# A change to a kernel

A Trainium2 kernel in Tile. Each change is traced through the code before it is run; then its result is given, and at the end why.

## The inputs

From the reference program:

~~~python
D_MODEL = 1024
BATCH = 1
SEQ = 1024
DEPTH = 2
N_A_LAYERS = (DEPTH + 1) // 2
N_B_LAYERS = DEPTH // 2
DEEPNORM_ALPHA = (2.0 * DEPTH) ** 0.25
DEEPNORM_BETA = (8.0 * DEPTH) ** -0.25
LN_EPS = 1e-5
RMS_EPS = 1e-5
GLA_HEADS = 4
GLA_DK_TOTAL = D_MODEL // 2
GLA_DV_TOTAL = D_MODEL
GLA_DK = GLA_DK_TOTAL // GLA_HEADS
GLA_DV = GLA_DV_TOTAL // GLA_HEADS
GLA_GATE_RANK = 16
GLA_GATE_TAU = 16.0
GLA_CHUNK = 64
GLA_IN = 2 * GLA_DK_TOTAL + 2 * GLA_DV_TOTAL + GLA_GATE_RANK
SWA_GROUPS = ((128, 1), (512, 4), (2048, 16))
SWA_N_GROUPS = len(SWA_GROUPS)
SWA_HEAD_DIM = 128
SWA_Q_HEADS = 8
SWA_KV_HEADS = 2
SWA_REP = SWA_Q_HEADS // SWA_KV_HEADS
SWA_OUT = SWA_Q_HEADS * SWA_HEAD_DIM
SWA_Q_TOTAL = SWA_N_GROUPS * SWA_OUT
SWA_IN = SWA_Q_TOTAL + SWA_OUT
SWA_KV_HALF = SWA_N_GROUPS * SWA_KV_HEADS * SWA_HEAD_DIM
SWA_KV_TOTAL = 2 * SWA_KV_HALF
SWA_BLOCK = 128
ROPE_THETA = 10000.0
N_MIXERS = 2
RMS_EPS_2 = 1e-6
Q_BLOCK = 128
MAX_POS_OFFSET = 4096
DA_HEADS = 8
def setup_inputs(seed=0):
    out = dict(first_inputs(seed))
    for name, value in second_inputs(seed + 1).items():
        if name != "x":
            out[name + "_2"] = value
    return out
def setup_inputs(seed=0):
    import zlib
    import numpy as np
    out = dict(_drawn_inputs(seed))
    spreads = {}
    factors = {'gla_w_a2': 2.706,
     'gla_b_a2': 6.492,
     'gla_norm_g': 8.0,
     'norm_g0_2': 6.451,
     'lam_q1_2': 7.681,
     'lam_k1_2': 5.957,
     'lam_q2_2': 5.891,
     'lam_k2_2': 8.0,
     'subln_g_2': 6.041,
     'ada_b1_2': 5.0,
     'norm_g1_2': 8.0,
     'q_a_norm_g_2': 8.0,
     'kv_a_norm_g_2': 8.0,
     'final_norm_g_2': 2.965}
    for name, (base, spread) in spreads.items():
        noise = np.random.default_rng([zlib.crc32(name.encode()), seed]).standard_normal(out[name].shape)
        drawn = base * np.exp(spread * noise) if base else spread * noise
        out[name] = __import__('jax').numpy.asarray(drawn.astype(out[name].dtype))
    for name, factor in factors.items():
        out[name] = (out[name] * factor).astype(out[name].dtype)
    return out
~~~

## The kernel

This version passes the check below. Parts that the changes do not touch are left out, as marked.

~~~python
import math
from collections import deque
from contextlib import ExitStack
import numpy as _np
import concourse.bass as bass
from concourse import mybir
F32 = mybir.dt.float32
F32R = mybir.dt.float32r
U8 = mybir.dt.uint8
I32 = mybir.dt.int32
AF = mybir.ActivationFunctionType
OP = mybir.AluOpType
AX = mybir.AxisListType.X
PSUM = bass.MemoryType.PSUM
# ... lines 15 to 28 left out
class Fill:
    def __init__(self):
        self.units, self.cur, self.tag, self.done, self.credit = deque(), deque(), None, set(), 0.0
    def add(self, *units):
        self.units.extend(units)
    def step(self):
        if not self.cur:
            if not self.units:
# ... lines 37 to 45 stand in the diff
            self.done.add(self.tag)
        return cost
    def give(self, ns):
        self.credit += ns
        while self.credit > 0:
            c = self.step()
            if c is None:
                self.credit = 0.0
                return
            self.credit -= c
    def need(self, tag):
        while tag not in self.done:
            if self.step() is None:
                raise KeyError(tag)
# ... lines 60 to 65 stand in the diff
    def prep(self):
        if self.w is None:
            self.w = self._prep()
class Kern:
    def __init__(self, tc, A, out, stop):
        self.tc, self.nc, self.A, self.out, self.stop = tc, tc.nc, A, out, stop
    def dram(self, name, shape):
        return self.nc.dram_tensor(name, shape, F32).ap()
    def lo(self, eng, out, src, hi):
        eng.tensor_tensor(out, src, hi.bitcast(F32), op=OP.subtract)
    def mm3(self, ps, l, r, first, last):
        mm = self.nc.tensor.matmul
        mm(ps, l[0], r[0], start=first, stop=False)
        mm(ps, l[0], r[1], start=False, stop=False)
        mm(ps, l[1], r[0], start=False, stop=last)
    def wunit(self, src, kts=8, mean=None):
        nc, wp = self.nc, self.wp
        raw = wp.tile([128, kts, 128], F32, name="wraw", bufs=2)
# ... lines 84 to 86 left out
        hi = wp.tile([128, kts, 128], F32R, name="whi", bufs=2)
        lo = wp.tile([128, kts, 128], F32R, name="wlo", bufs=2)
# ... lines 89 to 91 left out
    def wwide(self, pool, src, bufs, kt=8):
        nc = self.nc
        hi = pool.tile([128, kt, 256], F32R, name="wvhi", bufs=bufs)
        lo = pool.tile([128, kt, 256], F32R, name="wvlo", bufs=bufs)
        st = min(kt, 2)
# ... lines 97 to 102 left out
    def u_t(self, tag, wfn, evac, x=None, kts=8, halves=(0, 1)):
        u = Unit(tag, wfn)
        ps = {}
        def piece(hf, kt):
            xh, xl = x or (self.xh, self.xl)
# ... lines 108 to 114 stand in the diff
            for kt in range(kts):
                u.pieces.append((lambda hf=hf, kt=kt: piece(hf, kt), 650))
        return u
    def u_v(self, tag, wfn, evac, sts=range(8), x=None, kts=8, sel=None):
        u = Unit(tag, wfn)
        ps = {}
        def piece(st, k0):
            xh, xl = x or (self.xh, self.xl)
            if k0 == 0:
# ... lines 124 to 132 stand in the diff
        for st in sts:
            for k0 in range(0, kts, 2):
                u.pieces.append((lambda st=st, k0=k0: piece(st, k0), 655))
        return u
    def u_gate(self, h, src, pool):
        def evac(hf, s, ps):
            z = pool.tile([128, 512], F32, name="zt", bufs=2)
            (self.nc.vector.tensor_copy if hf else self.nc.scalar.copy)(z, ps)
            self.nc.sync.dma_start(self.zd[h, :, s], z)
        return self.u_t(("g", h), lambda: self.wunit(src), evac)
    def vec(self, name, j=0, n=1):
        o = VOFF[name][0] + j
        return self.vecs[:, o:o + n]
    def build(self):
        tc, nc, A = self.tc, self.nc, self.A
        with ExitStack() as ctx:
            self.cp = cp = ctx.enter_context(tc.tile_pool(name="const", bufs=1))
            self.xp = ctx.enter_context(tc.tile_pool(name="xt", bufs=1))
# ... lines 151 to 158 stand in the diff
            self.ones_r = cp.tile([128, 128], F32R, name="ones_r")
            self.cv = cp.tile([128, 4], F32, name="cv")
            self.mods = cp.tile([128, 2, 24], F32, name="mods")
# ... lines 162 to 189 left out
    def gla(self):
        tc, nc, A = self.tc, self.nc, self.A
        V, S, G, T = nc.vector, nc.scalar, nc.gpsimd, nc.tensor
        with ExitStack() as ctx:
# ... lines 194 to 196 left out
            gp = early.enter_context(tc.tile_pool(name="gla1", bufs=1))
# ... lines 198 to 200 left out
            wa = gp.tile([128, 8, 128], F32R, name="wa")
            V.memset(wa.bitcast(F32), 0.0)
            S.copy(wa[:, :, 0:16], war)
            self.lo(V, wa[:, :, 32:48], war, wa[:, :, 0:16])
            for hf in range(2):
                for kt in range(8):
# ... lines 207 to 214 stand in the diff
            nc.sync.dma_start(wa2[0:16, :], A["gla_wa2"])
# ... lines 216 to 219 left out
            for li in range(7):
                G.tensor_copy(masks[:, li * 256:li * 256 + 256].rearrange("p (c i) -> p c i", i=64),
                              mraw[:, li:li + 1, :].to_broadcast([128, 4, 64]))
            alr = g0.tile([64, 1024], F32, name="alr")
            for hf in range(2):
# ... lines 225 to 236 stand in the diff
                return self.u_t(("q", h), lambda: self.wunit(A["gla_wq"][h]), lambda hf, s, ps: V.tensor_scalar(
                    qT[h][:, s], ps, 128.0 ** -0.5, None, op0=OP.mult))
            def u_k(h):
                kT[h] = gp.tile([128, 1024], F32, name="kT", bufs=2)
                return self.u_t(("k", h), lambda: self.wunit(A["gla_wk"][h]), lambda hf, s, ps: S.copy(kT[h][:, s], ps))
            def u_vv(h):
                v[h] = gp.tile([128, 8, 256], F32, name="v")
                return self.u_v(("v", h), lambda: self.wwide(gp, A["gla_wv"][h], 1),
                                lambda st, ps: (S.copy if st % 2 else V.tensor_copy)(v[h][:, st, :], ps))
            def u_g(h):
                return self.u_gate(h, A["gla_wg"][h], gp)
            fill.add(u_q(0), u_k(0))
            for h in range(4):
# ... lines 250 to 261 stand in the diff
        V, S, G, T = nc.vector, nc.scalar, nc.gpsimd, nc.tensor
# ... lines 263 to 266 left out
        for hf in range(2):
# ... lines 268 to 272 left out
        S.activation(ab, ab, AF.Exp, scale=-1.0)
        S.activation(ab, ab, AF.Ln, bias=self.one)
        V.tensor_tensor(la, la, ab, op=OP.subtract)
# ... lines 276 to 280 left out
        for hf in range(2):
# ... lines 282 to 319 left out
        S.activation(e, e, AF.Exp, scale=tau)
        kh = gp.tile([128, 1024], F32, name="ktl", bufs=2)
        V.tensor_tensor(kh, kT, e, op=OP.mult)
        e = gp.tile([128, 1024], F32, name="e", bufs=2)
        S.activation(e, b, AF.Exp, scale=tau)
        qh = gp.tile([128, 1024], F32, name="la")
        G.tensor_tensor(qh, qT, e, op=OP.mult)
# ... lines 327 to 331 left out
        for hf in range(2):
            pt = pp.tile([128, 4, 128], F32, name="ms")
# ... lines 334 to 337 left out
        st = None
        for hf in range(2):
# ... lines 340 to 345 left out
                    pu = pp.tile([128, 256], F32, name="ms")
# ... lines 347 to 352 left out
                    nst = gp.tile([128, 256], F32, name="st", bufs=2)
# ... lines 354 to 359 left out
            pr = pp.tile([128, 512], F32, name="ms")
# ... lines 361 to 368 left out
            rs = gp.tile([128, 512], F32, name="rs")
            S.activation(rs, pr, AF.Ln, bias=self.eps5, scale=1.0 / 256.0)
            S.activation(rs, rs, AF.Exp, scale=-0.5)
            for d in range(2):
                y = gp.tile([128, 512], F32, name="y", bufs=2)
# ... lines 374 to 401 stand in the diff
                part = gp.tile([128, 2], F32, name="part")
                for hf in range(2):
                    raw = gp.tile([128, 512], F32, name="xa", bufs=2)
                    nc.sync.dma_start(raw, A[("gla_won", "swa_won")[i]][kt, :, half(hf)])
# ... lines 406 to 412 stand in the diff
        V.tensor_tensor(lp, lam[:, 0:4:2, :], lam[:, 1:4:2, :], op=OP.mult)
        ls = gp.tile([128, 2], F32, name="ls")
        V.tensor_reduce(ls, lp, AX, OP.add)
        S.activation(ls, ls, AF.Exp)
# ... lines 417 to 425 left out
        for hf in range(2):
            s = half(hf)
            pi_ = gp.tile([128, 512], I32, name="xb")
            nc.sync.dma_start(pi_, A["positions"][:, s].to_broadcast([128, 512]))
            ang = gp.tile([128, 512], F32, name="xc")
            V.tensor_copy(ang, pi_)
            V.tensor_scalar(ang, ang, inv[:, 0:1], None, op0=OP.mult)
            for f in range(2):
                k = gp.tile([128, 512], F32, name="xb")
                r = gp.tile([128, 512], F32, name="xa", bufs=2)
# ... lines 436 to 445 left out
                else:
                    V.tensor_scalar(r, r, lim, -lim, op0=OP.min, op1=OP.max)
# ... lines 448 to 453 stand in the diff
        ctx = ExitStack()
        bx = ctx.enter_context(tc.tile_pool(name=name, bufs=2, side="right", reuse_waits="tile"))
        pp = ctx.enter_context(tc.tile_pool(name=name + "ps", bufs=2, space=PSUM, side="right", reuse_waits="tile"))
        octx = ExitStack()
        bo = octx.enter_context(tc.tile_pool(name=name + "o", bufs=2, side="right", reuse_waits="tile"))
        mm2 = octx.enter_context(tc.tile_pool(name=name + "mm", bufs=2, space=PSUM, side="right", reuse_waits="tile"))
# ... lines 460 to 471 left out
            rs = bx.tile([128, 512], F32, name="rs")
# ... lines 473 to 475 left out
        def finish(hf, X, pst, last):
# ... lines 477 to 480 left out
            if ln is not None:
                if mod is not None:
                    pst = pp.tile([128, 512], F32, name="stat")
                for c in range(8):
                    x = X[c]
                    V.tensor_tensor(x, x, rs, op=OP.mult)
# ... lines 487 to 494 stand in the diff
                if mod is None:
                    return
                rs = rstd(pst, self.eps6)
            for c in range(8):
                t = bx.tile([128, 512], F32, name="t")
                V.tensor_tensor(t, X[c], rs, op=OP.mult)
                if mod is None:
                    V.tensor_scalar(t, t, self.vec("final_g", c), None, op0=OP.mult)
# ... lines 503 to 510 stand in the diff
        for hf in range(2):
            s = half(hf)
            oh, ol = [], []
            for kt in range(8):
# ... lines 515 to 524 left out
                oh.append(a)
                ol.append(b)
            mu = None
# ... lines 528 to 535 stand in the diff
            pst = pp.tile([128, 512], F32, name="stat")
# ... lines 537 to 567 left out
        class Rest:
            pass
# ... lines 570 to 582 stand in the diff
        tc, nc, A = self.tc, self.nc, self.A
        V, S, G, T = nc.vector, nc.scalar, nc.gpsimd, nc.tensor
        RES = (1, 4, 8)
        SWAP = ((0, 64, 64), (64, 0, 64))
        scale = 128.0 ** -0.5
        with ExitStack() as ctx:
            sp = ctx.enter_context(tc.tile_pool(name="swa", bufs=1, reuse_waits="tile"))
            band = sp.tile([128, 3, 128], F32, name="band")
            nc.sync.dma_start(band, A["swa_band"])
            sel = sp.tile([128, 4, 128], F32, name="sel")
# ... lines 593 to 623 left out
            pp = ctx.enter_context(tc.tile_pool(name="swps", bufs=2, space=PSUM, reuse_waits="tile"))
            K, Q, P, ST, OO = {}, {}, {}, {}, {}
            C = ap.tile([128, 1024], F32, name="C")
            Sn = ap.tile([128, 1024], F32, name="Sn")
            nc.sync.dma_start(C, A["swa_cos"])
            nc.sync.dma_start(Sn, A["swa_sin"])
            def u_rope(tag, store, src, name, g, bufs):
                def prep():
                    store[tag] = ap.tile([128, 1024], F32, name=name, bufs=bufs)
                    return self.wunit(src)
                def evac(hf, s, ps):
                    t1, t2 = self.rope(ap, ps, C, Sn, s, SWAP)
                    if g == 0:
                        V.tensor_tensor(store[tag][:, s], t1, t2, op=OP.add)
                    else:
                        r = RES[g]
                        n = 512 // r
                        d = store[tag].rearrange("p (r i) -> p i r", r=r)[:, n * hf:n * hf + n, :]
                        V.tensor_tensor(d, t1.rearrange("p (i r) -> p i r", r=r), t2.rearrange("p (i r) -> p i r", r=r),
                                        op=OP.add)
                return self.u_t(tag, prep, evac)
# ... lines 645 to 653 left out
            def stat(h, g, st, b):
# ... lines 655 to 657 left out
                if g == 1:
                    return st1[:, b // 2, st, b % 2:b % 2 + 1]
                return st2[:, b, st:st + 1]
# ... lines 661 to 666 stand in the diff
                N3, st1, st2, nm = ST[h]
                lst, width = blocks[g]
                p = P[g] = ap.tile([128, width], F32, name=f"P{g}")
                q, k = Q[("q", h, g)], K[("k", kv, g)]
                for b2 in range(0, 8, 2):
                    sc = pp.tile([128, 2, 256], F32, name="sc")
# ... lines 673 to 713 left out
                D = ap.tile([128, 3, 8], F32, name="D")
# ... lines 715 to 743 left out
            def values(h, g, wts):
# ... lines 745 to 765 left out
                for b, prev, off, w_ in blocks[g][0]:
                    V.tensor_scalar(P[g][:, off:off + w_], P[g][:, off:off + w_], wts[g][:, b:b + 1], None, op0=OP.mult)
                    pt = pp.tile([128, 256], F32, name="pt", bufs=1)
                    for j in range(w_ // 128):
                        T.transpose(pt[:, j * 128:j * 128 + 128], P[g][:, off + j * 128:off + j * 128 + 128], self.ident)
                    PT = ap.tile([128, 256], F32, name="PT", bufs=3)
                    (V.tensor_copy if n % 2 else S.copy)(PT[:, :w_], pt[:, :w_])
                    n += 1
                    if prevs is not None:
                        flush()
                    prevs = (b, w_, PT)
# ... lines 777 to 793 stand in the diff
                    values(h, g, wts)
                    if g == 2:
                        for hf in range(2):
                            s = half(hf)
                            y = ap.tile([128, 512], F32, name="y", bufs=2)
                            (V.tensor_copy if hf else S.copy)(y, OO[h][hf])
# ... lines 800 to 805 stand in the diff
        Sn = p.tile([128, 1024], F32, name="Sn", bufs=1)
        self.nc.sync.dma_start(C, self.roped[0])
# ... lines 808 to 823 stand in the diff
        rows = (slice(0, 64), slice(64, 128))
        with ExitStack() as ctx:
            with tc.tile_pool(name="dav", bufs=1, reuse_waits="tile") as vp:
# ... lines 827 to 845 left out
            dp = ctx.enter_context(tc.tile_pool(name="da", bufs=1, reuse_waits="tile"))
            pp = ctx.enter_context(tc.tile_pool(name="daps", bufs=1, space=PSUM, reuse_waits="tile"))
# ... lines 848 to 850 left out
            QS, KH, KL, VH = {}, {}, {}, {}
            def u_q(h):
                def prep():
# ... lines 854 to 866 stand in the diff
                    KH[h] = [dp.tile([128, 1024], F32R, name=f"kh{c}", bufs=2) for c in range(2)]
                    KL[h] = dp.tile([128, 1024], F32R, name="kl", bufs=2)
                    return self.wunit(A["da_wk"][h])
                def evac(hf, s, ps):
                    t1, t2 = self.rope(dp, ps, C, Sn, s, self.SWAP64)
                    V.tensor_tensor(t1, t1, t2, op=OP.add)
                    for c in range(2):
                        a, b = rows[c], rows[1 - c]
                        S.copy(KH[h][c][a, s], t1[a])
                        V.tensor_copy(KH[h][c][b, s], t1[a])
                        self.lo(G, KL[h][a, s], t1[a], KH[h][c][a, s])
                return self.u_t(("k", h), prep, evac)
            def load_v(h):
                vr = dp.tile([128, 8, 128], F32, name="vr")
                nc.sync.dma_start(vr, self.vd[h // 2][:, :, (h % 2) * 128:(h % 2) * 128 + 128])
                vh = dp.tile([128, 8, 128], F32R, name="vh", bufs=2)
                vl = dp.tile([128, 8, 128], F32R, name="vl", bufs=2)
                S.copy(vh, vr)
# ... lines 885 to 895 stand in the diff
                po = pp.tile([128, 512], F32, name="po")
                o, pr = po[:, 0:256], po[:, 256:512]
                vh, vl = VH[h]
                PTh, PTl = PT.pop(qb)
                for j in range(8):
                    self.mm3(o, (vh[:, j, :], vl[:, j, :]), (PTh[:, j, :], PTl[:, j, :]), j == 0, j == 7)
                sq = dp.tile([128, 256], F32, name="sq", bufs=2)
                S.activation(sq, o, AF.Square)
# ... lines 904 to 921 stand in the diff
                    for c in range(2):
                        sc = pp.tile([128, 1024], F32, name="sc", bufs=2)
# ... lines 924 to 928 left out
                        p = dp.tile([128, 1024], F32, name="P", bufs=3)
                        S.activation(p, sc, AF.Exp, bias=dn[:, 2 + c:3 + c], accum_out=dn[:, c:c + 1])
                        P.append(p)
                    V.reciprocal(dn[:, 0:2], dn[:, 0:2])
                    V.tensor_tensor(dn[:, 1:2], dn[:, 1:2], self.nlam, op=OP.mult)
# ... lines 934 to 950 stand in the diff
        V, S, G, T = nc.vector, nc.scalar, nc.gpsimd, nc.tensor
        scale = 192.0 ** -0.5
        rows = (slice(0, 64), slice(64, 128))
        with ExitStack() as ctx:
            mp = ctx.enter_context(tc.tile_pool(name="mla", bufs=1, reuse_waits="tile"))
            ck = [mp.tile([128, 2, 1024], F32R, name=f"ck{i}") for i in range(2)]
            rot, qa, kp = [], [], []
            with tc.tile_pool(name="ml0", bufs=1, reuse_waits="tile") as p0:
# ... lines 959 to 961 left out
                    def prep():
                        if c not in w:
                            w[c] = self.wunit(A["mla_w"][first + c])
                        return w[c]
# ... lines 966 to 973 left out
                    ps = self.mmp.tile([128, 512], F32, name="mm")
# ... lines 975 to 991 left out
                    wr = self.wp.tile([128, 8, 128], F32, name="wraw", bufs=2)
                    nc.sync.dma_start(wr[:, :, 0:64], A["mla_wkp"])
                    nc.sync.dma_start(wr[:, :, 64:128], A["mla_wkp"])
                    wh = self.wp.tile([128, 8, 128], F32R, name="whi", bufs=2)
# ... lines 996 to 1019 left out
                mq = ctx.enter_context(tc.tile_pool(name="mlq", bufs=1, side="right", reuse_waits="tile"))
                rot += self.load_rope(mq)
                C, Sn = rot
                qa += [mq.tile([128, 3, 1024], F32R, name=f"qa{i}") for i in range(2)]
                kp += [mq.tile([128, 1024], F32R, name=f"kp{i}") for i in range(2)]
# ... lines 1025 to 1031 stand in the diff
                    S.copy(d[0][:, s], ps)
                    self.lo(V, d[1][:, s], ps, d[0][:, s])
# ... lines 1034 to 1040 stand in the diff
                    V.tensor_tensor(t1, t1, t2, op=OP.add)
                    for c in range(2):
# ... lines 1043 to 1075 stand in the diff
                    self.mm3(o, (vh[:, j, vc], vl[:, j, vc]), (PTh[:, j, :], PTl[:, j, :]), j == 0, j == 7)
# ... lines 1077 to 1090 stand in the diff
                    sc = pp.tile([128, 1024], F32, name="sc", bufs=2)
                    for hf in range(2):
                        s = half(hf)
                        T.matmul(sc[:, s], qp[c][:, qsl], kp[0][:, s], start=True, stop=False)
                        T.matmul(sc[:, s], qp[c][rows[c], qsl], kp[1][rows[c], s], start=False, stop=False)
                        self.mm3(sc[:, s], (qn[0][:, qsl], qn[1][:, qsl]), (kn[0][:, s], kn[1][:, s]), False, True)
# ... lines 1097 to 1119 stand in the diff
    return _np.ascontiguousarray(w.reshape(k // 128, 128, c // n, n).transpose(2, 1, 0, 3))
def _lay(i):
# ... lines 1122 to 1171 left out
    ms = []
# ... lines 1173 to 1195 left out
    A = {n: nc.dram_tensor("in_" + n, a.shape, mybir.dt.from_np(a.dtype), kind="ExternalInput").ap()
         for n, a in arrays.items()}
# ... lines 1198 to 1208 left out
~~~

## The check

Each version is built for the chip and then run in the instruction-level simulator with its race detector on. The run must end, and the outputs must be finite and agree with the reference within bounds. A version can fail by a data race, a semaphore race, a deadlock, NaN or inf, wrong values, a read of memory that it has not written, or a refusal by the build. The simulator fills memory that was never written with NaN and refuses most reads of bytes that still belong to an earlier tile. Tile gives a tile its slot at its first write; tiles of one tag take their slots in the order in which the code first writes them, while other ready work may be reordered; a deadlock over slots is found when the kernel is built. The race detector takes semaphore waits and drains, with what follows from them, as order. Queue order serves between TensorE's matmuls and transposes, except in the row-tile case below; on another engine it does not order a compute instruction's write after an earlier compute instruction's read, whatever the distance. It also counts as data races, when nothing orders them, two engines on one PSUM bank and 32-partition quadrant, reads included; two matmuls from different row tiles of one tiling mode into one bank and quadrant; and two Pool instructions in which different Q7 cores both read or both write the same 16 partitions, the cores being counted from each operand's start partition. A wait on an engine's compute instruction covers its earlier compute instructions. Most reads of SBUF or PSUM bytes last written under another tensor's name are refused, padding included.

## Change 1, to the kernel above

~~~diff
--- before.py
+++ after.py
@@ -37,9 +37,9 @@
                 return None
             u = self.units.popleft()
             u.prep()
-            if self.units:
-                self.units[0].prep()
             self.cur, self.tag = deque(u.pieces), u.tag
+        if self.units:
+            self.units[0].prep()
         f, cost = self.cur.popleft()
         f()
         if not self.cur:
@@ -60,6 +60,11 @@
     def drain(self):
         while self.step() is not None:
             pass
+class Parts:
+    def __init__(self, tiles, per):
+        self.tiles, self.per = tiles, per
+    def __call__(self, kt):
+        return self.tiles[kt // self.per][:, kt % self.per, :]
 class Unit:
     def __init__(self, tag, prep):
         self.tag, self._prep, self.w, self.pieces = tag, prep, None, []
@@ -108,7 +113,7 @@
             s = half(hf)
             if kt == 0:
                 ps[hf] = self.mmp.tile([128, 512], F32, name="mm")
-            self.mm3(ps[hf], (u.w[0][:, kt, :], u.w[1][:, kt, :]), (xh[:, kt, s], xl[:, kt, s]), kt == 0, kt == kts - 1)
+            self.mm3(ps[hf], (u.w[0][:, kt, :], u.w[1][:, kt, :]), (xh(kt)[:, s], xl(kt)[:, s]), kt == 0, kt == kts - 1)
             if kt == kts - 1:
                 evac(hf, s, ps[hf])
         for hf in halves:
@@ -124,9 +129,9 @@
                 ps[st] = self.mmp.tile([128, 256], F32, name="mm")
             for kt in (k0, k0 + 1):
                 if sel is None:
-                    pick = lambda t: t[:, kt, st * 128:st * 128 + 128]
+                    pick = lambda t: t(kt)[:, st * 128:st * 128 + 128]
                 else:
-                    pick = lambda t: sel(t[:, kt, :], st)
+                    pick = lambda t: sel(t(kt), st)
                 self.mm3(ps[st], (pick(xh), pick(xl)), (u.w[0][:, kt, :], u.w[1][:, kt, :]), kt == 0, kt == kts - 1)
             if k0 + 2 >= kts:
                 evac(st, ps[st])
@@ -151,8 +156,8 @@
             self.wp = ctx.enter_context(tc.tile_pool(name="w", bufs=2))
             self.mmp = ctx.enter_context(tc.tile_pool(name="mm", bufs=2, space=PSUM))
             ctx.enter_context(tc.manual_schedule(engines={mybir.EngineType.PE}))
-            self.xh = self.xp.tile([128, 8, 1024], F32R, name="xh")
-            self.xl = self.xp.tile([128, 8, 1024], F32R, name="xl")
+            self.xh, self.xl = (Parts([self.xp.tile([128, 4, 1024], F32R, name=f"{n}{i}") for i in range(2)], 4)
+                                for n in ("xh", "xl"))
             self.vecs = cp.tile([128, NVEC], F32, name="vecs")
             self.ident = cp.tile([128, 128], F32, name="ident")
             self.ones = cp.tile([128, 128], F32, name="ones")
@@ -207,8 +212,8 @@
                     s = half(hf)
                     raw = gp.tile([128, 512], F32, name="xraw", bufs=4)
                     nc.sync.dma_start(raw, A["xT"][kt, :, s])
-                    S.copy(self.xh[:, kt, s], raw)
-                    self.lo(V, self.xl[:, kt, s], raw, self.xh[:, kt, s])
+                    S.copy(self.xh(kt)[:, s], raw)
+                    self.lo(V, self.xl(kt)[:, s], raw, self.xh(kt)[:, s])
             nc.sync.dma_start(self.ident, A["ident"])
             wa2 = g0.tile([64, 512], F32, name="wa2")
             V.memset(wa2, 0.0)
@@ -225,12 +230,13 @@
                 s = half(hf)
                 ps = self.mmp.tile([128, 512], F32, name="mm")
                 for kt in range(8):
-                    T.matmul(ps, wa[:, kt, :], self.xh[:, kt, s], start=kt == 0, stop=False)
-                    T.matmul(ps, wa[:, kt, :], self.xl[:, kt, s], start=False, stop=kt == 7)
+                    T.matmul(ps, wa[:, kt, :], self.xh(kt)[:, s], start=kt == 0, stop=False)
+                    T.matmul(ps, wa[:, kt, :], self.xl(kt)[:, s], start=False, stop=kt == 7)
                 V.tensor_copy(alr[:, s], ps[:64])
             early.close()
             gp = ctx.enter_context(tc.tile_pool(name="gla", bufs=1, reuse_waits="tile"))
             fill = Fill()
+            self.sc = None
             qT, kT, v = {}, {}, {}
             def u_q(h):
                 qT[h] = gp.tile([128, 1024], F32, name="qT", bufs=2)
@@ -250,12 +256,14 @@
                 fill.need(("k", h))
                 fill.add(u_vv(h))
                 if h < 3:
-                    fill.add(u_q(h + 1), u_k(h + 1), u_g(h))
+                    ada = [self.u_ada(gp, pp, i // 6, i % 6) for i in range(4 * h, 4 * h + 4)]
+                    fill.add(ada[0], u_q(h + 1), ada[1], u_k(h + 1), ada[2], u_g(h), ada[3])
                 else:
                     fill.add(*[u_g(i) for i in range(3, 8)])
                 self.gla_core(gp, pp, fill, h, qT[h], kT[h], v[h], wa2, alr, masks)
-                if h < 3:
-                    self.extras(gp, pp, h)
+                if h == 2:
+                    fill.need(("ada", 1, 5))
+                    self.extras(gp)
             fill.drain()
     def gla_core(self, gp, pp, fill, h, qT, kT, v, wa2, alr, masks):
         nc = self.nc
@@ -374,28 +382,39 @@
                 V.scalar_tensor_tensor(y, o[d], self.vec("norm_g", 2 * h + d), rs, op0=OP.mult, op1=OP.mult)
                 nc.sync.dma_start(self.od[2 * h + d, :, s], y)
             fill.give(2500)
-    def extras(self, gp, pp, i):
+    def u_ada(self, gp, pp, i, t):
+        nc, A = self.nc, self.A
+        V, S, T = nc.vector, nc.scalar, nc.tensor
+        acc = {}
+        def prep():
+            if self.sc is None:
+                self.sc = gp.tile([128, 8], F32, name="sc")
+                S.activation(self.sc, self.vec("c", 0, 8), AF.Silu)
+            acc[0] = gp.tile([128, 512], F32, name="xb")
+            for kt in range(8):
+                raw = gp.tile([128, 512], F32, name="xa", bufs=2)
+                nc.sync.dma_start(raw, A[f"ada_w{i}"][kt, :, t * 512:t * 512 + 512])
+                if kt == 0:
+                    V.tensor_scalar(acc[0], raw, self.sc[:, 0:1], None, op0=OP.mult)
+                else:
+                    V.scalar_tensor_tensor(acc[0], raw, self.sc[:, kt:kt + 1], acc[0], op0=OP.mult, op1=OP.add)
+            return acc[0]
+        def piece():
+            pm = pp.tile([128, 512], F32, name="ms")
+            T.matmul(pm, self.ones, acc[0], start=True, stop=True)
+            d = gp.tile([128, 4, 128], F32, name="xc")
+            V.tensor_tensor(d, pm.rearrange("p (j n) -> p j n", n=128),
+                            self.ident[:, None, :].to_broadcast([128, 4, 128]), op=OP.mult)
+            col = gp.tile([128, 4], F32, name="col")
+            V.tensor_reduce(col, d, AX, OP.add)
+            V.tensor_tensor(self.mods[:, i, t * 4:t * 4 + 4], col, self.vec(f"ada_b{i}", t * 4, 4), op=OP.add)
+        u = Unit(("ada", i, t), prep)
+        u.pieces.append((piece, 858))
+        return u
+    def extras(self, gp):
         nc, A = self.nc, self.A
         V, S, G, T = nc.vector, nc.scalar, nc.gpsimd, nc.tensor
-        if i < 2:
-            sc = gp.tile([128, 8], F32, name="sc")
-            S.activation(sc, self.vec("c", 0, 8), AF.Silu)
-            for t in range(6):
-                acc = gp.tile([128, 512], F32, name="xb")
-                for kt in range(8):
-                    raw = gp.tile([128, 512], F32, name="xa", bufs=2)
-                    nc.sync.dma_start(raw, A[f"ada_w{i}"][kt, :, t * 512:t * 512 + 512])
-                    if kt == 0:
-                        V.tensor_scalar(acc, raw, sc[:, 0:1], None, op0=OP.mult)
-                    else:
-                        V.scalar_tensor_tensor(acc, raw, sc[:, kt:kt + 1], acc, op0=OP.mult, op1=OP.add)
-                pm = pp.tile([128, 512], F32, name="ms")
-                T.matmul(pm, self.ones, acc, start=True, stop=True)
-                V.tensor_tensor(acc.rearrange("p (j n) -> p j n", n=128), pm.rearrange("p (j n) -> p j n", n=128),
-                                self.ident[:, None, :].to_broadcast([128, 4, 128]), op=OP.mult)
-                col = gp.tile([128, 4], F32, name="col")
-                V.tensor_reduce(col, acc.rearrange("p (j n) -> p j n", n=128), AX, OP.add)
-                V.tensor_tensor(self.mods[:, i, t * 4:t * 4 + 4], col, self.vec(f"ada_b{i}", t * 4, 4), op=OP.add)
+        for i in range(2):
             V.scalar_tensor_tensor(self.gsc[:, i, :], self.mods[:, i, 8:16], 1.0, self.vec(f"norm_g{i}", 0, 8),
                                    op0=OP.add, op1=OP.mult)
             for kt in range(8):
@@ -406,7 +425,6 @@
                     V.tensor_reduce(part[:, hf:hf + 1], raw, AX, OP.add)
                 V.tensor_tensor(self.wbar[:, i, kt:kt + 1], part[:, 0:1], part[:, 1:2], op=OP.add)
             V.tensor_scalar(self.wbar[:, i, :], self.wbar[:, i, :], 1.0 / 1024.0, None, op0=OP.mult)
-            return
         lam = gp.tile([128, 4, 64], F32, name="xb")
         nc.sync.dma_start(lam, A["lam"].to_broadcast([128, 4, 64]))
         lp = gp.tile([128, 2, 64], F32, name="xc")
@@ -448,6 +466,17 @@
                     S.activation(r, r, AF.Sin)
                     V.tensor_scalar(r, r, inv[:, 1:2], None, op0=OP.mult)
                 nc.sync.dma_start(self.roped[f][:, s], r)
+    def rsqrt(self, pool, x, n):
+        G = self.nc.gpsimd
+        y = pool.tile([128, n], F32, name="ry")
+        t = pool.tile([128, n], F32, name="rt")
+        G.tensor_scalar(y.bitcast(I32), x.bitcast(I32), -0.5, 1597463007.0, op0=OP.mult, op1=OP.add)
+        for _ in range(3):
+            G.tensor_tensor(t, y, y, op=OP.mult)
+            G.tensor_tensor(t, t, x, op=OP.mult)
+            G.tensor_scalar(t, t, -0.5, 1.5, op0=OP.mult, op1=OP.add)
+            G.tensor_tensor(y, y, t, op=OP.mult)
+        return y
     def boundary(self, name, wo, res, res_out, ln=None, gate=None, mod=None):
         tc, nc = self.tc, self.nc
         V, S, G, T = nc.vector, nc.scalar, nc.gpsimd, nc.tensor
@@ -487,8 +516,8 @@
                     V.tensor_scalar(x, x, self.vec(f"ln_g{ln}", c), self.vec(f"ln_b{ln}", c), op0=OP.mult, op1=OP.add)
                     nc.sync.dma_start(res_out[c, :, s], x)
                     if mod is None:
-                        S.copy(self.xh[:, c, s], x)
-                        self.lo(G, self.xl[:, c, s], x, self.xh[:, c, s])
+                        S.copy(self.xh(c)[:, s], x)
+                        self.lo(G, self.xl(c)[:, s], x, self.xh(c)[:, s])
                     else:
                         add_stat(pst, split_sq(x), c)
                         yield
@@ -503,8 +532,8 @@
                     nc.sync.dma_start(self.out[c, :, s], t)
                     continue
                 V.tensor_scalar(t, t, self.gsc[:, mod, c:c + 1], self.mods[:, mod, c:c + 1], op0=OP.mult, op1=OP.add)
-                S.copy(self.xh[:, c, s], t)
-                self.lo(G if c % 2 else V, self.xl[:, c, s], t, self.xh[:, c, s])
+                S.copy(self.xh(c)[:, s], t)
+                self.lo(G if c % 2 else V, self.xl(c)[:, s], t, self.xh(c)[:, s])
         tail = iter(())
         mean = self.wbar[:, ln, :] if ln is not None else None
         units = [Unit(None, lambda c=c: self.wunit(wo[c], mean=mean)) for _ in range(2) for c in range(8)]
@@ -528,8 +557,8 @@
             if ln is not None:
                 pm = pp.tile([128, 512], F32, name="stat")
                 for c in range(8):
-                    T.matmul(pm, self.ones_r, self.xh[:, c, s], start=c == 0, stop=False)
-                    T.matmul(pm, self.ones_r, self.xl[:, c, s], start=False, stop=c == 7)
+                    T.matmul(pm, self.ones_r, self.xh(c)[:, s], start=c == 0, stop=False)
+                    T.matmul(pm, self.ones_r, self.xl(c)[:, s], start=False, stop=c == 7)
                 mu = bo.tile([128, 512], F32, name="mu", bufs=1)
                 S.activation(mu, pm, AF.Copy, scale=1.0 / 1024.0)
             X = []
@@ -570,13 +599,19 @@
         r = Rest()
         r.tail, r.close = tail, ctx.close
         return r
-    def rope(self, rp, ps, C, Sn, s, swap):
+    def rope(self, rp, ps, C, Sn, s, swap, scale=None):
         nc = self.nc
         sw = rp.tile([128, 512], F32, name="sw", bufs=1)
         for a, b, n in swap:
-            nc.scalar.copy(sw[a:a + n], ps[b:b + n])
+            if scale is None:
+                nc.scalar.copy(sw[a:a + n], ps[b:b + n])
+            else:
+                nc.scalar.activation(sw[a:a + n], ps[b:b + n], AF.Copy, scale=scale)
         t1 = rp.tile([128, 512], F32, name="t1", bufs=1)
-        nc.vector.tensor_tensor(t1, ps, C[:, s], op=OP.mult)
+        if scale is None:
+            nc.vector.tensor_tensor(t1, ps, C[:, s], op=OP.mult)
+        else:
+            nc.vector.scalar_tensor_tensor(t1, ps, scale, C[:, s], op0=OP.mult, op1=OP.mult)
         nc.gpsimd.tensor_tensor(sw, sw, Sn[:, s], op=OP.mult)
         return t1, sw
     def swa(self, before):
@@ -661,6 +696,7 @@
             def scores(h, g):
                 kv = h // 4
                 fill.need(("q", h, g))
+                fill.need(("k", kv, g))
                 if g == 0:
                     ST[h] = (ap.tile([128, 3, 2, 8], F32, name="N3"), ap.tile([128, 4, 2, 2], F32, name="st1"),
                              ap.tile([128, 8, 2], F32, name="st2"), ap.tile([128, 3, 8], F32, name="nm"))
@@ -777,17 +813,22 @@
                     fill.give(700)
                 flush()
             fill = Fill()
-            fill.add(*[u_rope(("k", 0, g), K, A["swa_wk"][g * 2], "K", g, 4) for g in range(3)])
-            for h in range(8):
-                for g in range(3):
-                    fill.add(u_rope(("q", h, g), Q, A["swa_wq"][g * 8 + h], "q", g, 3))
-                    if h == 3:
-                        fill.add(u_rope(("k", 1, g), K, A["swa_wk"][g * 2 + 1], "K", g, 4))
-                if h not in (0, 3):
+            u_kk = lambda kv, g: u_rope(("k", kv, g), K, A["swa_wk"][g * 2 + kv], "K", g, 4)
+            u_qq = lambda h, g: u_rope(("q", h, g), Q, A["swa_wq"][g * 8 + h], "q", g, 3)
+            def after(h, g):
+                if h < 7:
+                    fill.add(u_qq(h + 1, g))
+                if h == 3 and g < 2:
+                    fill.add(u_kk(1, g + 1))
+                if g == 2:
+                    if h == 2:
+                        fill.add(u_kk(1, 0))
                     fill.add(self.u_gate(h, A["swa_wg"][h], ap))
-            fill.add(self.u_gate(0, A["swa_wg"][0], ap), self.u_gate(3, A["swa_wg"][3], ap))
+            for g in range(3):
+                fill.add(u_kk(0, g), u_qq(0, g))
             for g in range(3):
                 scores(0, g)
+                after(0, g)
             for h in range(8):
                 wts = weights(h)
                 for g in range(3):
@@ -800,6 +841,7 @@
                             nc.sync.dma_start(self.od[h, :, s], y)
                     if h < 7:
                         scores(h + 1, g)
+                        after(h + 1, g)
             fill.drain()
     def load_rope(self, p):
         C = p.tile([128, 1024], F32, name="C", bufs=1)
@@ -808,16 +850,14 @@
         self.nc.sync.dma_start(Sn, self.roped[1])
         return C, Sn
     SWAP64 = ((0, 32, 32), (32, 0, 32), (64, 96, 32), (96, 64, 32))
-    def attend(self, pp, P, PTh, PTl, qo, gap):
+    def attend(self, pp, P, PTh, PTl, qo, j):
         nc = self.nc
-        for j in range(2):
-            pt = pp.tile([128, 4, 128], F32, name="pt", bufs=1)
-            for i in range(4):
-                nc.tensor.transpose(pt[:, i, :], P[:, (4 * j + i) * 128:(4 * j + i) * 128 + 128], self.ident)
-            hi = PTh[:, 4 * j:4 * j + 4, qo:qo + 128]
-            nc.scalar.copy(hi, pt)
-            self.lo(nc.vector, PTl[:, 4 * j:4 * j + 4, qo:qo + 128], pt, hi)
-            gap()
+        pt = pp.tile([128, 4, 128], F32, name="pt", bufs=1)
+        for i in range(4):
+            nc.tensor.transpose(pt[:, i, :], P[:, (4 * j + i) * 128:(4 * j + i) * 128 + 128], self.ident)
+        hi = PTh[:, 4 * j:4 * j + 4, qo:qo + 128]
+        nc.scalar.copy(hi, pt)
+        self.lo(nc.vector, PTl[:, 4 * j:4 * j + 4, qo:qo + 128], pt, hi)
     def da(self, before):
         tc, nc, A = self.tc, self.nc, self.A
         V, S, G, T = nc.vector, nc.scalar, nc.gpsimd, nc.tensor
@@ -854,13 +894,12 @@
                     QS[h] = [dp.tile([128, 1024], F32R, name=f"qs{c}", bufs=2) for c in range(2)]
                     return self.wunit(A["da_wq"][h])
                 def evac(hf, s, ps):
-                    t1, t2 = self.rope(dp, ps, C, Sn, s, self.SWAP64)
+                    t1, t2 = self.rope(dp, ps, C, Sn, s, self.SWAP64, scale=0.125)
                     V.tensor_tensor(t1, t1, t2, op=OP.add)
                     for c in range(2):
                         a, b = rows[c], rows[1 - c]
-                        S.activation(QS[h][c][a, s], t1[a], AF.Copy, scale=0.125)
-                        V.scalar_tensor_tensor(QS[h][c][b, s], t1[a], 0.125, QS[h][c][a, s].bitcast(F32), op0=OP.mult,
-                                               op1=OP.subtract)
+                        S.copy(QS[h][c][a, s], t1[a])
+                        self.lo(G, QS[h][c][b, s], t1[a], QS[h][c][a, s])
                 return self.u_t(("q", h), prep, evac)
             def u_k(h):
                 def prep():
@@ -885,11 +924,7 @@
                 self.lo(G, vl, vr, vh)
                 VH[h] = (vh, vl)
             fill = Fill()
-            for h in range(8):
-                fill.add(u_q(h), u_k(h))
-                if h:
-                    fill.add(self.u_gate(h - 1, A["da_wz"][h - 1], dp))
-            fill.add(self.u_gate(7, A["da_wz"][7], dp))
+            fill.add(u_q(0), u_k(0))
             PT, PP, den = {}, {}, {}
             def pv(qb):
                 h = qb // 4
@@ -904,18 +939,21 @@
                 return h, qb % 4, o, pr, sq
             def norm(h, qb, o, pr, sq):
                 T.matmul(pr, self.ones, sq, start=True, stop=True)
-                rs = dp.tile([128, 256], F32, name="rs", bufs=1)
-                S.activation(rs, pr, AF.Ln, bias=self.eps6, scale=1.0 / 128.0)
-                S.activation(rs, rs, AF.Exp, scale=-0.5)
+                ms = dp.tile([128, 256], F32, name="ms")
+                S.activation(ms, pr, AF.Identity, bias=self.eps6, scale=1.0 / 128.0)
+                rs = self.rsqrt(dp, ms, 256)
                 y = dp.tile([128, 256], F32, name="y", bufs=2)
                 V.scalar_tensor_tensor(y, o, sub, rs, op0=OP.mult, op1=OP.mult)
                 nc.sync.dma_start(self.od[h, :, qb * 256:qb * 256 + 256], y)
-            for i in range(64 + 3):
+            for i in range(64 + 1):
                 if i < 64:
                     h, t = divmod(i, 8)
                     if t == 0:
                         fill.need(("k", h))
                         load_v(h)
+                        if h < 7:
+                            fill.add(u_q(h + 1), u_k(h + 1))
+                        fill.add(self.u_gate(h, A["da_wz"][h], dp))
                     q0 = t * 128
                     dn = dp.tile([128, 4], F32, name="den", bufs=2)
                     P = []
@@ -934,17 +972,20 @@
                     V.tensor_scalar(P[1], P[1], dn[:, 1:2], None, op0=OP.mult)
                     V.scalar_tensor_tensor(P[0], P[0], dn[:, 0:1], P[1], op0=OP.mult, op1=OP.add)
                     PP[i] = P[0]
-                fill.give(900)
-                nrm = None
-                if i >= 3 and i % 2 == 1:
-                    nrm = pv((i - 3) // 2)
                 j = i - 1
                 if 0 <= j < 64:
                     if j % 2 == 0:
                         PT[j // 2] = (dp.tile([128, 8, 256], F32R, name="PTh"), dp.tile([128, 8, 256], F32R, name="PTl"))
-                    self.attend(pp, PP.pop(j), *PT[j // 2], (j % 2) * 128, lambda: fill.give(1400))
-                if nrm is not None:
-                    norm(*nrm)
+                    p = PP.pop(j)
+                    self.attend(pp, p, *PT[j // 2], (j % 2) * 128, 0)
+                    fill.give(2200)
+                    self.attend(pp, p, *PT[j // 2], (j % 2) * 128, 1)
+                    fill.give(1100)
+                    if j % 2:
+                        fill.give(500)
+                        nrm = pv(j // 2)
+                        fill.give(700)
+                        norm(*nrm)
             fill.drain()
     def mla(self, before):
         tc, nc, A = self.tc, self.nc, self.A
@@ -1025,7 +1066,9 @@
                 pre.drain()
             ap = ctx.enter_context(tc.tile_pool(name="mlat", bufs=1, reuse_waits="tile"))
             pp = ctx.enter_context(tc.tile_pool(name="mlps", bufs=1, space=PSUM, reuse_waits="tile"))
-            big = [self.xp.tile([128, 4, 8, 256], F32R, name=n) for n in ("xh", "xl")]
+            pt_ = self.xp.tile([128, 2, 8, 256], F32R, name="xh0")
+            p_ = self.xp.tile([128, 4, 1024], F32, name="xh1")
+            v_ = [self.xp.tile([128, 2, 8, 256], F32R, name=f"xl{i}") for i in range(2)]
             QP, QN, KN, VH = {}, {}, {}, {}
             def split_to(d):
                 def evac(hf, s, ps):
@@ -1034,7 +1077,7 @@
                 return evac
             def u_qp(pr):
                 def prep():
-                    QP[pr] = [ap.tile([128, 1024], F32R, name=f"qp{c}") for c in range(2)]
+                    QP[pr] = [ap.tile([128, 1024], F32R, name=f"qp{c}", bufs=2) for c in range(2)]
                     return self.wunit(A["mla_wqp"][pr], kts=3)
                 def evac(hf, s, ps):
                     t1, t2 = self.rope(ap, ps, C, Sn, s, self.SWAP64)
@@ -1043,33 +1086,31 @@
                         a, b = rows[c], rows[1 - c]
                         S.copy(QP[pr][c][a, s], t1[a])
                         V.tensor_tensor(QP[pr][c][b, s], t1[a], QP[pr][c][a, s].bitcast(F32), op=OP.subtract)
-                return self.u_t(("qp", pr), prep, evac, x=qa, kts=3)
+                return self.u_t(("qp", pr), prep, evac, x=(Parts(qa[:1], 3), Parts(qa[1:], 3)), kts=3)
             def u_vv(pr):
                 def prep():
-                    VH[pr] = (big[1][:, 2 * (pr % 2)], big[1][:, 2 * (pr % 2) + 1])
+                    VH[pr] = (v_[pr % 2][:, 0], v_[pr % 2][:, 1])
                     return self.wwide(ap, A["mla_wv"][pr], 1, kt=2)
                 def evac(st, ps):
                     S.copy(VH[pr][0][:, st, :], ps)
                     self.lo(V, VH[pr][1][:, st, :], ps, VH[pr][0][:, st, :])
-                return self.u_v(("v", pr), prep, evac, x=ck, kts=2)
+                return self.u_v(("v", pr), prep, evac, x=[Parts([t], 2) for t in ck], kts=2)
             def u_n(tag, h, D, src, x, kts):
-                u = self.u_t((tag, h), None, lambda hf, s, ps: split_to(D[h])(hf, s, ps), x=x, kts=kts)
+                u = self.u_t((tag, h), None, lambda hf, s, ps: split_to(D[h])(hf, s, ps), x=[Parts([t], kts) for t in x], kts=kts)
                 def prep():
                     D[h] = [ap.tile([128, 1024], F32R, name=f"{tag}{i}", bufs=2) for i in range(2)]
                     return self.wunit(src, kts=kts)
                 u._prep = prep
                 return u
             fill = Fill()
-            for h in range(8):
-                fill.add(u_n("kn", h, KN, A["mla_wkn"][h], ck, 2), u_n("qn", h, QN, A["mla_wqn"][h], qa, 3))
-                if h % 2 == 0:
-                    fill.add(u_qp(h // 2), u_vv(h // 2))
-            PT, PP = {}, {}
+            units = lambda h: (u_n("kn", h, KN, A["mla_wkn"][h], ck, 2), u_n("qn", h, QN, A["mla_wqn"][h], qa, 3))
+            fill.add(*units(0), u_qp(0), u_vv(0))
+            PP = {}
             def pv(qb):
                 h = qb // 4
                 c = h % 2
                 vh, vl = VH[h // 2]
-                PTh, PTl = PT.pop(qb)
+                PTh, PTl = pt_[:, 0], pt_[:, 1]
                 o = pp.tile([128, 256], F32, name="po")
                 vc = slice(c * 128, c * 128 + 128)
                 for j in range(8):
@@ -1077,14 +1118,17 @@
                 y = ap.tile([128, 256], F32, name="y")
                 S.copy(y, o)
                 nc.sync.dma_start(self.od[h, :, (qb % 4) * 256:(qb % 4) * 256 + 256], y)
-            rate = 0.30
-            for i in range(64 + 3):
+            for i in range(64 + 2):
                 if i < 64:
                     h, t = divmod(i, 8)
                     if t == 0:
                         fill.need(("qn", h))
                         if h % 2 == 0:
                             fill.need(("qp", h // 2))
+                        if h < 7:
+                            fill.add(*units(h + 1))
+                        if h % 2 and h < 7:
+                            fill.add(u_qp(h // 2 + 1), u_vv(h // 2 + 1))
                     c = h % 2
                     qp, qn, kn = QP[h // 2], QN[h], KN[h]
                     qsl = slice(t * 128, t * 128 + 128)
@@ -1097,23 +1141,22 @@
                     dn = ap.tile([128, 3], F32, name="den", bufs=2)
                     V.tensor_reduce(dn[:, 0:1], sc, AX, OP.max)
                     V.tensor_scalar(dn[:, 1:2], dn[:, 0:1], -scale, None, op0=OP.mult)
-                    P = ap.tile([128, 1024], F32, name="P", bufs=2)
+                    P = p_[:, i % 4, :]
                     S.activation(P, sc, AF.Exp, bias=dn[:, 1:2], scale=scale, accum_out=dn[:, 2:3])
                     V.reciprocal(dn[:, 2:3], dn[:, 2:3])
                     V.tensor_scalar(P, P, dn[:, 2:3], None, op0=OP.mult)
                     PP[i] = P
-                    fill.give(2160 * rate)
-                if i >= 3 and i % 2 == 1:
-                    qb = (i - 3) // 2
-                    if qb % 8 == 0:
-                        fill.need(("v", qb // 8))
-                    pv(qb)
-                    fill.give(2700 * rate)
-                j = i - 1
+                j = i - 2
                 if 0 <= j < 64:
-                    if j % 2 == 0:
-                        PT[j // 2] = (big[0][:, j // 2 % 2 * 2], big[0][:, j // 2 % 2 * 2 + 1])
-                    self.attend(pp, PP.pop(j), *PT[j // 2], (j % 2) * 128, lambda: fill.give(435 * rate))
+                    p = PP.pop(j)
+                    self.attend(pp, p, pt_[:, 0], pt_[:, 1], (j % 2) * 128, 0)
+                    fill.give(1300)
+                    self.attend(pp, p, pt_[:, 0], pt_[:, 1], (j % 2) * 128, 1)
+                    if j % 2:
+                        fill.give(1300)
+                        if j % 16 == 1:
+                            fill.need(("v", j // 16))
+                        pv(j // 2)
             fill.drain()
 def _chunks(w, n=128):
     k, c = w.shape
~~~

### Trace

1. Hunks in order.
- `Fill.step`: the look-ahead `self.units[0].prep()` runs on every step.
- `Parts` is new; `xh`/`xl` (32 KiB each) become `xh0, xh1, xl0, xl1` (16 KiB each).
- `u_t`, `u_v`, the x load, the alr matmuls and the boundary index through `xh(kt)`.
- GLA: twelve `u_ada` units replace the ada part of `extras` (tags `sc, xa, xb, xc, col`, PSUM `ms`).
- `rsqrt` on Pool: tags `ry`, `rt`.
- `rope` gets `scale`.
- SWA: units are added by `after`, and K is now needed explicitly.
- `attend` handles one half per call.
- DA: q low part moves to Pool; units are added per head; `pv` and `norm` move; tag `ms` replaces `rs`.
- MLA: PT in `xh0`, P in `xh1`, V in `xl0/xl1`; `qp` gets bufs=2; range is 66.

2. Fill. Can the look-ahead hold more than two weight slots? Unit n is popped and prepared, then n+1 is prepared. During n's later pieces `prep` returns at once, because `if self.w is None` is false. Unit n+2 is prepared only once n+1 is popped, when n's pieces are all issued. `whi`/`wlo` with bufs=2 therefore hold n and n+1. A unit added late, while another is current and none is queued, is prepared at the next step, still one ahead.

3. Parts. `tiles[kt // 4][:, kt % 4, :]`: kt=0 gives tile 0 row 0, kt=3 tile 0 row 3, kt=4 tile 1 row 0, kt=7 tile 1 row 3. The result is [128,1024], so `[:, s]` and `t(kt)[:, st*128:...]` have the old shapes. `Parts(qa[:1], 3)` serves kt 0..2 and `Parts([t], 2)` serves kt 0..1. `qa` is a list filled by `qa += [...]` in the ml0 block, before `u_qp` slices it. Left-out lines cannot be checked for a remaining `self.xh[...]`; none is visible.

4. GLA ada units. Indices for h=0 are 0..3, h=1 4..7, h=2 8..11; i//6, i%6 covers (0,0) to (1,5). Can `xb` (one slot) stall? The queue is v(h), ada, q, ada, k, ada, g, ada, then v(h+1). Two ada units are never adjacent, so the next `acc` is prepared only after the previous `T.matmul(pm, self.ones, acc[0], ...)` has been issued. Its slot waits on an earlier PE instruction, so no circle forms. `raw` rotates over two slots, each freed by the V op that reads it.

5. PSUM `ms` inside `gla_core`: a piece may fall between a core `ms` allocation and its use. The bufs value and the exact give points are in left-out lines. The piece holds a slot only until the V multiply into `d`. A deadlock would need every `ms` slot to be held for a later PE instruction; nothing printed shows that. This remains an open risk.

6. `extras` runs at h==2 after `fill.need(("ada", 1, 5))`, the last ada unit in a first-in queue, so all 48 columns of `mods` are written in code order before `gsc` reads `self.mods[:, i, 8:16]`. The loop does both i, then the lam and rope tables once. `self.sc` is written once, in the first prep, before any multiply.

7. SWA slots. K has four: (0,0..2), then (1,0), added at `after(2,2)`. k(1,1) reuses K(0,0), whose last reader is scores(3,0); it is added in `after(3,0)`, called after that. k(1,2) follows scores(3,1). k(1,0) takes the free fourth slot. Q has three: q(h+1,g) is added after scores(h,g). For scores(4,0), q(4,0) and k(1,0) are queued; for scores(4,2), k(1,2) was added at `after(3,1)` and q(4,2) at `after(3,2)`. Gates 0..7 each appear once. No `KeyError`, no circle.

8. DA units. q(0),k(0) come first; at t==0 of h, q(h+1),k(h+1), gate h. QS(h+1) takes the slot of head h-1, whose scores are already issued. Range 65 gives j up to 63. `PTh`/`PTl` have one slot: pair j//2 is allocated at even j after `pv` of the previous pair. P has three: P0(i-1), P0(i), P1(i); attend(i-1) follows, and exp(i) needs nothing later. For h=1, `load_v(1)` at i=8 takes the second `vh` slot; pv(3) at j=7, also i=8, reads VH[0] because `h = qb // 4` is 0. Consistent.

9. `norm`: `ms` in SBUF is written by ScalarE from PSUM `pr`, and `rsqrt` reads it on Pool, so no Pool operand is in PSUM. The seed computes bits·(-0.5)+1597463007 in fp32; bits near 1.06e9 round within 64, harmless. Seed error about 3.4% becomes roughly 1.8e-3, 5e-6, then fp32 rounding over three rounds. The argument is mean square plus eps, positive. The V op has one PSUM input `o` and `rs` in SBUF. `o` and `pr` share a bank; the `start=True` of `pr` clears bits, not data, and o's sum is complete.

10. DA space. Tables 8, qs 16, kh 16, kl 8, vr/vh/vl 20, PT 16, P 12, sq+y 4, ms/ry/rt 3, sw+t1 4, zt 4: about 111 KiB. With xt 64 and weights 24 that is 199 KiB plus small constants, against 208. The hunk adds 2 KiB.

11. The q low part on Pool: `self.lo(G, QS[h][c][b, s], t1[a], QS[h][c][a, s])`. For c=0, inputs start at 0 and output at 64; c=1 the reverse. Do different Q7 cores meet? Each has 64 partitions, four cores counted from the start. The two writes go to different tiles and different partitions, and so do the reads. A rewrite of the same QS bytes two heads later uses the same start, hence the same cores. `t1` is read by Pool at the same start for each c in both u_q and u_k. Against full-width Pool ops (`sw`, `ry`) the bytes are disjoint; if partitions alone counted, the unchanged `KL` write at start 64 would already be of that kind. Some doubt remains about how widely that rule is applied.

12. Rope scale 0.125 is a power of two, so folding it in earlier is exact. `scalar_tensor_tensor(t1, ps, scale, C)` has one PSUM input.

13. MLA. P is `p_[:, i % 4, :]`, read at i+2, overwritten at i+4. PT has one pair: attend(j=2) writes columns that pv(0) read, and pv(0) precedes it in PE order; the copies wait by overlap. v(pr+1) is added at i=16pr+8 and overwrites pair pr-1, whose last pv is at i=16pr+1. `need(("v", j // 16))` at j=1, 17, 33, 49 names queued units. Last trip i=65: j=63, pv(31). `qp` bufs=2 adds 8 KiB and the removed `P` bufs=2 frees 8 KiB. `xh0` as [2,8,256] is 16 KiB, equal to its slot; its first write waits for the old tile's accessors, all issued before.

14. Weighing. No certain fault was found. The riskiest new access is the single PT pair in `xh0` rewritten right after `pv`; it is closed by tracked overlap on the same tile and by PE order. Lesser doubts are the `ms` PSUM slots inside `gla_core` and the Pool writes across halves. The forecast is that the version passes.

Verdict before the run: it passes the check (chance of passing: 73 in 100).

### Result

The version passed the check.

## Why change 1 passed

A near version deadlocked:

~~~text
DeadlockException: Deadlock detected!
Tile wvhi_22851 (needed by I-22855, InstTensorCopy from kernel.py::105) is waiting for a slot of tag 'wvhi' (without tag= or offset=, a tile's tag is its name) of pool 'mlat' (bufs=1); all of that tag's slots are held by wvhi_22115.
Tile kn0_21786 (needed by I-21923, InstTensorCopy from kernel.py::1069) is waiting for a slot of tag 'kn0' (without tag= or offset=, a tile's tag is its name) of pool 'mlat' (bufs=2); all of that tag's slots are held by kn0_21005, kn0_21500.
[cut]
~~~

From that version to this one (the hunks that bear on the fault; 6 others are left out):

~~~diff
--- before.py
+++ after.py
@@ -1072,5 +1078,5 @@
             def u_qp(pr):
                 def prep():
-                    QP[pr] = [ap.tile([128, 1024], F32R, name=f"qp{c}") for c in range(2)]
+                    QP[pr] = [ap.tile([128, 1024], F32R, name=f"qp{c}", bufs=2) for c in range(2)]
                     return self.wunit(A["mla_wqp"][pr], kts=3)
                 def evac(hf, s, ps):
@@ -1098,8 +1104,6 @@
                 return u
             fill = Fill()
-            for h in range(8):
-                fill.add(u_n("kn", h, KN, A["mla_wkn"][h], ck, 2), u_n("qn", h, QN, A["mla_wqn"][h], qa, 3))
-                if h % 2 == 0:
-                    fill.add(u_qp(h // 2), u_vv(h // 2))
+            units = lambda h: (u_n("kn", h, KN, A["mla_wkn"][h], ck, 2), u_n("qn", h, QN, A["mla_wqn"][h], qa, 3))
+            fill.add(*units(0), u_qp(0), u_vv(0))
             PP = {}
             def pv(qb):
@@ -1122,4 +1126,8 @@
                         if h % 2 == 0:
                             fill.need(("qp", h // 2))
+                        if h < 7:
+                            fill.add(*units(h + 1))
+                        if h % 2 and h < 7:
+                            fill.add(u_qp(h // 2 + 1), u_vv(h // 2 + 1))
                     c = h % 2
                     qp, qn, kn = QP[h // 2], QN[h], KN[h]
~~~

The weak place is the filler in MLA, whose matmuls share PE's fixed order with the scores. `kn0`/`kn1` have two slots each. `fill.add(*units(h + 1))` stands at `t == 0` of head h, so `kn` of h+1 reuses the slots of h-1, whose scores are all issued. `u_qp(h // 2 + 1)` joins at odd h, while `QP[h // 2]` still has scores to come; `bufs=2` gives it another slot.

The near version queued every head at once. By this version's printed costs and `give` calls (a count, not run, which takes the near version's to be the same), one head asks for 12 × 1300 = 15600 ns of filler, while its units average 2600 + 3900 + (3900 + 5240)/2 = 11070. Filler therefore ran ahead. A copy into a third `kn0` waits for a slot that later scores must free, while PE waits behind that copy's PSUM slot. The message shows the slot wait, not PE's: `kn0_21786` waits on `kn0_21005` and `kn0_21500`. The waiting `wvhi` is likely downstream. The single-slot `qp` was likely stuck as well, perhaps first; the cut message does not show it.

The old passing kernel also queued everything, with single `qp` slots, but `rate = 0.30` held filler to 10512 ns a head. The slot rule comes from the task's account of Tile and from the message.

On a chip. No chip run of this version is shown, and a pass in the simulator leaves that open.

The trace in hindsight. The forecast was right. Steps 7 and 8 applied the deciding test, that the last reader of the slot is issued before its successor is queued, to SWA and DA; in MLA, step 13 applied it to V alone among the filler's tiles. Step 13 checked V, P and PT in MLA and counted `qp` only as space ("adds 8 KiB"); it did not ask who frees `kn`, `qn` or `qp`, where the near version most likely failed. Step 14's "riskiest new access", the PT pair, is not that place. One step is false: step 11, "different tiles and different partitions, and so do the reads"; both operations read the one tile `t1`, in different halves. Step 5 rested on left-out lines; the pass settles that no `ms` deadlock arises. Step 11's doubt about the Pool writes is settled for the checker only.

To carry over. When filler units are interleaved into a fixed PE order, check for each tile that a unit writes and instructions outside the filler read that the unit is queued only after the last reader of the slot it will reuse has been issued, or else compare the filler time given per head with the cost of that head's units.
